# A change to a kernel

A Trainium2 kernel in Tile. Each change is traced through the code before it is run; then its result is given, and at the end why.

## The inputs

From the reference program:

~~~python
D_MODEL = 1024
BATCH = 1
SEQ = 512
DEPTH = 1
HEAD_DIM = 64
HEADS_PER_GROUP = 4
ATTN_PAIRS = ((128, 1), (512, 4), (2048, 16))
N_GROUPS = 3
N_ATTN_HEADS = N_GROUPS * HEADS_PER_GROUP
ATTN_WIDTH = N_ATTN_HEADS * HEAD_DIM
ATTN_OUT_WIDTH = HEADS_PER_GROUP * HEAD_DIM
ATTN_BLOCK = 128
ALIBI_MAX_EXP = 8.0
CONF_WIDTH = 768
CONF_KERNEL = 31
SC_WIDTH = 768
SC_KERNEL = 3
N_BRANCHES = 3
D_FF = 2816
FFN_KERNEL = 3
NORM_EPS = 1e-6
IN_WIDTHS = (ATTN_WIDTH, ATTN_WIDTH, ATTN_WIDTH, CONF_WIDTH, CONF_WIDTH, SC_WIDTH, SC_WIDTH, SC_WIDTH, N_BRANCHES * D_MODEL)
IN_WIDTH = 3 * ATTN_WIDTH + 2 * CONF_WIDTH + 3 * SC_WIDTH + N_BRANCHES * D_MODEL
kernel_name = 'hybrid_dilated_attn_conformer_shortconv_block'
_first_inputs = setup_inputs
_narrow_inputs = setup_inputs
~~~

The reference program's inputs, by name, type and shape:

~~~text
x: float32 [1, 512, 1024]
norm1_g: float32 [1, 1024]
w_in: float32 [1, 1024, 9216]
conf_dw_w: float32 [1, 31, 768]
conf_dw_b: float32 [1, 768]
conf_ln_g: float32 [1, 768]
conf_ln_b: float32 [1, 768]
w_conf_out: float32 [1, 768, 1024]
sc_dw_w: float32 [1, 3, 768]
w_sc_out: float32 [1, 768, 1024]
w_attn_out: float32 [1, 256, 1024]
w_o: float32 [1, 1024, 1024]
norm2_g: float32 [1, 1024]
w_up: float32 [1, 1024, 5632]
ffn_dw_w: float32 [1, 3, 5632]
w_down: float32 [1, 2816, 1024]
final_g: float32 [1024]
~~~

## The kernel

This version passes the check below.

~~~python
from collections import deque
from contextlib import ExitStack
import numpy as np
import concourse.bass as bass
import concourse.tile as tile
from concourse import mybir
from concourse._compat import with_exitstack
F32 = mybir.dt.float32
F32R = mybir.dt.float32r
AF = mybir.ActivationFunctionType
ALU = mybir.AluOpType
AX = mybir.AxisListType
P = 128
D = 1024
S = 512
KD = D // P
HEADS = 4
HD = 64
CONF = 768
KC = CONF // P
CONF_K = 31
DFF = 2816
KF = DFF // P
EPS = 1e-6
NEG = -1e30
N_HEADS_ALL = 12
UNIT = 8
N_UNITS = 1280
WARM = 10
EVERY = 1
GAP = 1
BUSY, FREE = 1.9, 3.0
G1, G2 = 0, 8
CW = 16
CB = CW + KC * CONF_K
LG = CB + KC
LB = LG + KC
SW = LB + KC
FW = SW + KC * 3
NPAR = FW + 2 * KF * 3
BRANCHES = (("w_sc_out", 2, KC), ("w_attn_out", 0, 2), ("w_conf_out", 1, KC))
def weight_units():
    aw = CONF // P
    a0, g0 = 18, 18 + aw
    b0, c0, x0 = 30, 36, 42
    gate0 = 48
    u = []
    for j in range(KC):
        for k in range(KD):
            u += [("w_in", k, a0 + j), ("w_in", k, g0 + j)]
    for g in range(3):
        for m in (0, 6):
            for p in range(2):
                u += [("w_in", k, m + 2 * g + p) for k in range(KD)]
        if g == 0:
            for k in range(KD):
                u += [("w_in", k, 12 + p) for p in range(2)]
    for k in range(KD):
        u += [("w_in", k, 14 + p) for p in range(4)]
    for j in range(KC):
        for m in (c0, x0, b0):
            u += [("w_in", k, m + j) for k in range(KD)]
    for name, br, n in BRANCHES:
        for s in range(KD + 1):
            if s < KD:
                u += [("w_in", k, gate0 + br * KD + s) for k in range(KD)]
            if s >= 1:
                u += [(name, k, s - 1) for k in range(n)]
    for j in range(KD):
        u += [("w_o", k, j) for k in range(KD)]
    for j in range(KF):
        for m in (j, KF + j):
            u += [("w_up", k, m) for k in range(KD)]
    for k in range(KF):
        u += [("w_down", k, c) for c in range(KD)]
    assert len(u) == N_UNITS
    return u
def score_bias():
    slopes = np.exp2(-8.0 * np.arange(1, N_HEADS_ALL + 1, dtype=np.float32) / np.float32(N_HEADS_ALL)).astype(np.float32)
    i = np.arange(P)
    out = np.zeros((4, P, 512), np.float32)
    q, k = i[:, None], np.arange(256)[None, :]
    steps = q + P - k
    ok = (steps >= 0) & (steps <= 128)
    for p in range(2):
        for h in range(2):
            b = np.where(ok, -(slopes[2 * p + h] * steps.astype(np.float32)), np.float32(NEG))
            out[p, :, h * 256 : (h + 1) * 256] = b
    s1 = i[:, None] - i[None, :]
    s2 = s1 // 4
    ok1 = (s1 >= 0) & (s1 <= 128)
    ok2 = (s1 >= 0) & (s2 <= 128) & (s1 % 4 == 0)
    for p in range(2):
        for h in range(2):
            b1 = np.where(ok1, -(slopes[4 + 2 * p + h] * (s1 * 4).astype(np.float32)), np.float32(NEG))
            b2 = np.where(ok2, -(slopes[8 + 2 * p + h] * (s2 * 16).astype(np.float32)), np.float32(NEG))
            out[2 + p, :, h * 256 : h * 256 + 128] = b1
            out[2 + p, :, h * 256 + 128 : (h + 1) * 256] = b2
    return out
def selector():
    s = np.zeros((4, 256), np.float32)
    for h in range(4):
        s[h, (h // 2) * 128 + (h % 2) * 64 : (h // 2) * 128 + (h % 2) * 64 + 64] = 1.0
    return s
@with_exitstack
def trunk(ctx: ExitStack, tc: tile.TileContext, xT, wts, par, bias, sel, ident, fg, out):
    nc = tc.nc
    cp = ctx.enter_context(tc.tile_pool(name="cp", bufs=1))
    wp = ctx.enter_context(tc.tile_pool(name="wp", bufs=3))
    tp = ctx.enter_context(tc.tile_pool(name="tp", bufs=62))
    sp = ctx.enter_context(tc.tile_pool(name="sp", bufs=2))
    pp = ctx.enter_context(tc.tile_pool(name="pp", bufs=8, space=bass.MemoryType.PSUM))
    V, A, T = nc.vector, nc.scalar, nc.tensor
    def t512(dt=F32, name="t", w=512):
        return tp.tile([P, w], dt, tag="t", name=name)
    def ps512(name="ps"):
        return pp.tile([P, 512], F32, tag="ps", name=name)
    chunks = {}
    def prep(c, pieces=1, load=True, work=True):
        n = UNIT * P // pieces
        cut = [slice(i * n, (i + 1) * n) for i in range(pieces)]
        if load:
            w32 = wp.tile([P, UNIT * P], F32, tag="w32", name=f"w32_{c}", bufs=4)
            hi = wp.tile([P, UNIT * P], F32R, tag="whi", name=f"whi_{c}", bufs=WB)
            lo = wp.tile([P, UNIT * P], F32R, tag="wlo", name=f"wlo_{c}", bufs=WB)
            for s in cut:
                nc.sync.dma_start(w32[:, s], wts[c][:, s])
            chunks[c] = (hi, lo)
            w32s[c] = w32
        if work:
            hi, lo = chunks[c]
            for s in cut:
                w_split(c, s)
    w32s = {}
    anchor = [None]
    def w_split(c, s):
        hi, lo = (q[:, s] for q in chunks[c])
        A.copy(hi, w32s[c][:, s])
        anchor[0] = V.tensor_tensor(out=lo, in0=w32s[c][:, s], in1=hi.bitcast(F32), op=ALU.subtract).ins
    WB = 4
    AHEAD = 2
    state = {"unit": 0, "prepped": 0}
    def take(n=1):
        u = state["unit"]
        c, o = divmod(u, UNIT)
        assert o + n <= UNIT
        while state["prepped"] <= min(c + AHEAD, N_UNITS // UNIT - 1):
            prep(state["prepped"])
            state["prepped"] += 1
        state["unit"] += n
        hi, lo = chunks[c]
        return hi[:, o * P : (o + n) * P], lo[:, o * P : (o + n) * P]
    def mm3(ps, w, x, first, last):
        T.matmul(ps, w[0], x[0], start=first, stop=False)
        T.matmul(ps, w[0], x[1], start=False, stop=False)
        T.matmul(ps, w[1], x[0], start=False, stop=last)
    ones32 = cp.tile([P, P], F32, name="ones32")
    V.memset(ones32, 1.0)
    ones = cp.tile([P, P], F32R, name="ones")
    A.copy(ones, ones32)
    zero = t512(F32R, "zero")
    V.memset(zero.bitcast(F32), 0.0)
    warm = ps512("warm")
    for _ in range(WARM):
        T.matmul(warm, zero[:, :P], zero, start=True, stop=True)
    par_sb = cp.tile([P, NPAR], F32, name="par_sb")
    def pc(i):
        return par_sb[:, i : i + 1]
    xts = [t512(name=f"xT{k}") for k in range(KD)]
    def load_x(k, eng=nc.sync):
        eng.dma_start(xts[k], xT[k])
    prep(0, 2, work=False)
    load_x(0, nc.scalar)
    nc.scalar.dma_start(par_sb, par)
    load_x(1)
    load_x(2)
    load_x(3)
    prep(1, 1, work=False)
    for k in range(4, KD):
        load_x(k)
    state["prepped"] = 2
    ident_sb = cp.tile([P, P], F32, name="ident_sb")
    nc.sync.dma_start(ident_sb, ident)
    sel32 = cp.tile([4, 256], F32, name="sel32")
    nc.sync.dma_start(sel32, sel)
    sel_sb = cp.tile([4, 256], F32R, name="sel_sb")
    def split(src, name, hi_scale=None):
        hi = t512(F32R, name + "h")
        lo = t512(F32R, name + "l")
        if hi_scale is None:
            A.copy(hi, src)
            V.tensor_tensor(out=lo, in0=src, in1=hi.bitcast(F32), op=ALU.subtract)
        else:
            A.activation(hi, src, AF.Copy, scale=hi_scale)
            V.scalar_tensor_tensor(out=lo, in0=src, scalar=hi_scale, in1=hi.bitcast(F32), op0=ALU.mult, op1=ALU.subtract)
        return hi, lo
    def tt(out, a, b, op):
        V.tensor_tensor(out=out, in0=a, in1=b, op=op)
    def sumup(parts, name):
        acc = t512(name=name + "acc")
        tt(acc, parts[0], parts[1], ALU.add)
        for q in parts[2:]:
            tt(acc, acc, q, ALU.add)
        return split(acc, name + "s")
    def colsum(hi, lo, name):
        ps = ps512(name + "ps")
        T.matmul(ps, ones, hi, start=True, stop=False)
        T.matmul(ps, ones, lo, start=False, stop=True)
        return ps
    def rsqrt_of(ps, n, name):
        a = t512(name=name + "a")
        V.tensor_scalar(out=a, in0=ps, scalar1=1.0 / n, scalar2=EPS, op0=ALU.mult, op1=ALU.add)
        y = t512(name=name + "y")
        A.activation(y, a, AF.Sqrt)
        r = t512(name=name + "r")
        V.reciprocal(out=r, in_=y)
        A.activation(y, r, AF.Square)
        V.scalar_tensor_tensor(out=y, in0=y, scalar=-0.5, in1=a, op0=ALU.mult, op1=ALU.mult)
        V.scalar_tensor_tensor(out=r, in0=y, scalar=1.5, in1=r, op0=ALU.add, op1=ALU.mult)
        return r
    class Queue:
        def __init__(self):
            self.q = deque()
        def add(self, fn, cost=0.7):
            self.q.append((cost, fn))
        credit = 0.0
        def run(self, budget):
            self.credit += budget
            while self.q and self.credit > 0:
                cost, fn = self.q.popleft()
                with tc.issue_after(anchor[0]):
                    fn()
                self.credit -= cost
        def drain(self):
            self.run(1e9)
    due = {}
    now = [0]
    starts = deque()
    def later(n, fn):
        due.setdefault(now[0] + n, []).append(fn)
    def slot():
        now[0] += 1
        for fn in due.pop(now[0], ()):
            fn()
        if starts and now[0] % EVERY == 0:
            starts.popleft()()
        conv.run(BUSY if due else FREE)
    xg = []
    for k in range(KD):
        w_split(k // 4, slice(k % 4 * 256, (k % 4 + 1) * 256))
        xg.append(split(xts[k], f"xg{k}", pc(G1 + k)))
    A.copy(sel_sb, sel32)
    box = {}
    def squares():
        sq = []
        for k in range(KD):
            q = t512(name=f"sq{k}")
            A.activation(q, xts[k], AF.Square)
            sq.append(q)
        return sumup(sq, "n1")
    def hn_of(k):
        def fn():
            y = t512(name=f"hy{k}")
            V.scalar_tensor_tensor(out=y, in0=xts[k], scalar=pc(G1 + k), in1=box["r1"], op0=ALU.mult, op1=ALU.mult)
            hn[k] = split(y, f"hn{k}")
        return fn
    hn = [None] * KD
    conv = Queue()
    apad = []
    cacc = [None] * KC
    def conf_in(j):
        pa, pg = ps512(f"pa{j}"), ps512(f"pg{j}")
        for k in range(KD):
            wa, wg = take(), take()
            mm3(pa, wa, xg[k], k == 0, k == KD - 1)
            mm3(pg, wg, xg[k], k == 0, k == KD - 1)
        return pa, pg
    def conf_gate(j, pa, pg):
        r1 = box["r1"]
        g = t512(name=f"cg{j}")
        tt(g, pg, r1, ALU.mult)
        A.activation(g, g, AF.Sigmoid)
        a = t512(name=f"ca{j}", w=512 + CONF_K - 1)
        V.memset(a[:, : CONF_K - 1], 0.0)
        av = a[:, CONF_K - 1 :]
        tt(av, pa, r1, ALU.mult)
        tt(av, av, g, ALU.mult)
        apad.append(a)
    def conv_tasks(j):
        def first():
            cacc[j] = t512(name=f"cc{j}")
            V.tensor_scalar(out=cacc[j], in0=apad[j][:, 0:512], scalar1=pc(CW + j * CONF_K), scalar2=pc(CB + j), op0=ALU.mult, op1=ALU.add)
        def tap(t):
            return lambda: V.scalar_tensor_tensor(
                out=cacc[j], in0=apad[j][:, t : t + 512], scalar=pc(CW + j * CONF_K + t), in1=cacc[j], op0=ALU.mult, op1=ALU.add
            )
        return [first] + [tap(t) for t in range(1, CONF_K)]
    conf = [None] * KC
    def ln_tasks():
        def mean_sum():
            parts = sumup(cacc, "lm")
            later(2, lambda: mean(parts))
        def mean(parts):
            ps = colsum(*parts, "lm")
            box["mu"] = t512(name="mu")
            A.activation(box["mu"], ps, AF.Copy, scale=1.0 / CONF)
            for i in range(3):
                later(1 + i, lambda i=i: centre(i))
        def centre(i):
            for j in (2 * i, 2 * i + 1):
                tt(cacc[j], cacc[j], box["mu"], ALU.subtract)
                q = t512(name=f"lq{j}")
                A.activation(q, cacc[j], AF.Square)
                box[f"lq{j}"] = q
            if i == 2:
                later(1, var_sum)
        def var_sum():
            parts = sumup([box[f"lq{j}"] for j in range(KC)], "lv")
            later(2, lambda: var(parts))
        def var(parts):
            box["lr"] = rsqrt_of(colsum(*parts, "lv"), CONF, "lv")
            for i in range(3):
                later(1 + i, lambda i=i: done(i))
        def done(i):
            for j in (2 * i, 2 * i + 1):
                tt(cacc[j], cacc[j], box["lr"], ALU.mult)
                y = t512(name=f"cy{j}")
                A.activation(y, cacc[j], AF.Silu, scale=pc(LG + j), bias=pc(LB + j))
                conf[j] = split(y, f"cf{j}")
        conv.add(mean_sum, 5)
    def perm(ap):
        return ap.rearrange("p (i c) -> p c i", c=4)
    def qk_tile(name, permuted):
        ps = ps512(name)
        for k in range(KD):
            mm3(ps, take(), hn[k], k == 0, k == KD - 1)
        hi, lo = t512(F32R, name + "h"), t512(F32R, name + "l")
        if permuted:
            v4 = lambda t: t.rearrange("p (c i) -> p c i", c=4)
            A.copy(v4(hi), perm(ps))
            tt(v4(lo), perm(ps), v4(hi.bitcast(F32)), ALU.subtract)
        else:
            A.copy(hi, ps)
            tt(lo, ps, hi.bitcast(F32), ALU.subtract)
        return hi, lo
    vt = {}
    U = {}
    stats = {}
    def v_tiles(s, n):
        pss = [ps512(f"pv{s}{t}") for t in range(4)]
        for k in range(KD):
            wh, wl = take(n // P)
            for t in range(4):
                if s == 0:
                    xh, xl = (q[:, t * P : (t + 1) * P] for q in hn[k])
                else:
                    xh, xl = (perm(q)[:, t] for q in hn[k])
                o = pss[t][:, :n]
                T.matmul(o, xh, wh, start=k == 0, stop=False)
                T.matmul(o, xl, wh, start=False, stop=False)
                T.matmul(o, xh, wl, start=False, stop=k == KD - 1)
            if k % (2 if s else 4) == 1 and k < KD - 1:
                slot()
        for t in range(4):
            ps = pss[t]
            hi, lo = t512(F32R, f"v{s}{t}h"), t512(F32R, f"v{s}{t}l")
            A.copy(hi[:, :n], ps[:, :n])
            tt(lo[:, :n], ps[:, :n], hi[:, :n].bitcast(F32), ALU.subtract)
            vt[s, t] = (hi, lo)
        slot()
    def block(s, t, p, qk, nm, l):
        n = 128 if (s == 0 and t == 0) else 256
        sc = t512(name=f"sc{s}{t}{p}")
        scv = sc[:, : 2 * n].rearrange("p (h k) -> p h k", h=2)
        bv = bias_sb[2 * s + p].rearrange("p (h k) -> p h k", h=2)[:, :, 256 - n :]
        for h in range(2):
            ps = ps512(f"psc{s}{t}{p}{h}")
            rows = slice(h * HD, (h + 1) * HD)
            qs = slice(t * P, (t + 1) * P)
            ks = slice(max(t - 1, 0) * P, (t + 1) * P) if s == 0 else qs
            for i, (q, k) in enumerate(qk):
                o = ps[:, :n] if s == 0 else ps[:, i * P : (i + 1) * P]
                qh, ql = q[p][0][rows, qs], q[p][1][rows, qs]
                kh, kl = k[p][0][rows, ks], k[p][1][rows, ks]
                T.matmul(o, qh, kh, start=True, stop=False)
                T.matmul(o, qh, kl, start=False, stop=False)
                T.matmul(o, ql, kh, start=False, stop=True)
            V.scalar_tensor_tensor(out=scv[:, h], in0=ps[:, :n], scalar=HD**-0.5, in1=bv[:, h], op0=ALU.mult, op1=ALU.add)
        c0 = t * 4 + p * 2
        V.tensor_reduce(out=nm[:, c0 : c0 + 2], in_=scv, op=ALU.max, axis=AX.X, negate=True)
        for h in range(2):
            A.activation(scv[:, h], scv[:, h], AF.Exp, bias=nm[:, c0 + h : c0 + h + 1], accum_out=l[:, c0 + h : c0 + h + 1])
        later(GAP, lambda: block_t(s, t, p, n, sc, scv))
    def block_t(s, t, p, n, sc, scv):
        pt = ps512(f"pt{s}{t}{p}")
        nb = n // P
        for h in range(2):
            for b in range(nb):
                T.transpose(pt[:, (b * 2 + h) * P : (b * 2 + h + 1) * P], scv[:, h, b * P : (b + 1) * P], ident_sb)
        w = nb * 256
        hi, lo = t512(F32R, f"pth{s}{t}{p}"), t512(F32R, f"ptl{s}{t}{p}")
        A.copy(hi[:, :w], pt[:, :w])
        tt(lo[:, :w], pt[:, :w], hi[:, :w].bitcast(F32), ALU.subtract)
        later(1, lambda: block_v(s, t, p, nb, hi, lo))
    def block_v(s, t, p, nb, hi, lo):
        po = ps512(f"po{s}{t}{p}")
        for b in range(nb):
            if s == 0:
                vv, co = vt[0, max(t - 1, 0) + b], p * P
            else:
                vv, co = vt[1, t], b * 256 + p * P
            vh, vl = (q[:, co : co + P] for q in vv)
            bs = slice(b * 256, (b + 1) * 256)
            T.matmul(po[:, :256], vh, hi[:, bs], start=b == 0, stop=False)
            T.matmul(po[:, :256], vh, lo[:, bs], start=False, stop=False)
            T.matmul(po[:, :256], vl, hi[:, bs], start=False, stop=b == nb - 1)
        for h in range(2):
            rows = slice(h * HD, (h + 1) * HD)
            if s == 0:
                A.copy(U[s, p][rows, t * P : (t + 1) * P], po[rows, h * P : (h + 1) * P])
            else:
                A.copy(perm(U[s, p][rows])[:, t], po[rows, h * P : (h + 1) * P])
        if (s, t, p) == (1, 3, 1):
            later(1, combine_rows)
    def attn_tasks(s, qk):
        nm = sp.tile([P, 16], F32, tag=f"nm{s}", name=f"nm{s}")
        l = sp.tile([P, 16], F32, tag=f"l{s}", name=f"l{s}")
        stats[s] = (nm, l)
        for p in range(2):
            U[s, p] = t512(name=f"U{s}{p}")
        for t in range(4):
            for p in range(2):
                starts.append(lambda t=t, p=p: block(s, t, p, qk, nm, l))
    oT = [None, None]
    def combine_rows():
        rows = {}
        for i, nm in enumerate(("m", "l")):
            for s in range(2):
                ps = ps512(f"st{nm}{s}")
                for t in range(4):
                    T.transpose(ps[0:4, t * P : (t + 1) * P], stats[s][i][:, t * 4 : (t + 1) * 4], ident_sb)
                r = t512(name=f"row{nm}{s}")[0:4]
                if s == 0:
                    A.copy(r, ps[0:4])
                else:
                    A.copy(perm(r), ps[0:4].rearrange("p (c i) -> p c i", c=4))
                rows[nm, s] = r
        mn = t512(name="mn")[0:4]
        tt(mn, rows["m", 0], rows["m", 1], ALU.min)
        e = {}
        den = t512(name="den")[0:4]
        for s in range(2):
            d = rows["m", s]
            tt(d, mn, d, ALU.subtract)
            A.activation(d, d, AF.Exp)
            e[s] = d
            tt(rows["l", s], rows["l", s], d, ALU.mult)
        tt(den, rows["l", 0], rows["l", 1], ALU.add)
        V.reciprocal(out=den, in_=den)
        f = {}
        for s in range(2):
            tt(e[s], e[s], den, ALU.mult)
            hi, lo = t512(F32R, f"fh{s}")[0:4], t512(F32R, f"fl{s}")[0:4]
            A.copy(hi, e[s])
            tt(lo, e[s], hi.bitcast(F32), ALU.subtract)
            f[s] = (hi, lo)
        for p in range(2):
            later(3 + p, lambda p=p: combine_out(f, p))
    def combine_out(f, p):
        if True:
            for s in range(2):
                ps = ps512(f"F{s}{p}")
                T.matmul(ps, sel_sb[:, p * P : (p + 1) * P], f[s][0], start=True, stop=False)
                T.matmul(ps, sel_sb[:, p * P : (p + 1) * P], f[s][1], start=False, stop=True)
                tt(U[s, p], ps, U[s, p], ALU.mult)
            tt(U[0, p], U[0, p], U[1, p], ALU.add)
            oT[p] = split(U[0, p], f"oT{p}")
    short = [None] * KC
    def sc_in(j):
        pt = []
        for n in "cxb":
            ps = ps512(f"p{n}{j}")
            for k in range(KD):
                mm3(ps, take(), hn[k], k == 0, k == KD - 1)
            slot()
            pt.append(ps)
            if n == "c":
                c = t512(name=f"sc_c{j}")
                A.copy(c, ps)
            elif n == "x":
                tt(c, ps, c, ALU.mult)
                y = t512(name=f"sc_y{j}")
                A.activation(y, c, AF.Copy, scale=pc(SW + 3 * j + 2))
                for t in (1, 0):
                    d = 2 - t
                    V.scalar_tensor_tensor(
                        out=y[:, d:], in0=c[:, : 512 - d], scalar=pc(SW + 3 * j + t), in1=y[:, d:], op0=ALU.mult, op1=ALU.add
                    )
            else:
                tt(y, ps, y, ALU.mult)
                short[j] = split(y, f"sh{j}")
    got = {}
    for j in range(KC):
        got[j] = conf_in(j)
        if j == 0:
            parts = squares()
            continue
        if j == 1:
            box["r1"] = rsqrt_of(colsum(*parts, "n1"), D, "n1")
        for i in (0, 1) if j == 1 else (j,):
            conf_gate(i, *got[i])
        if j < 5:
            for k in (2 * j - 2, 2 * j - 1):
                hn_of(k)()
        if j % 2 == 1:
            for a, b in zip(conv_tasks(j - 1), conv_tasks(j)):
                conv.add(a)
                conv.add(b)
        conv.run(2.1)
    ln_tasks()
    bias_sb = []
    for i in range(4):
        t = t512(name=f"bias{i}")
        nc.sync.dma_start(t, bias[i])
        bias_sb.append(t)
    def qk_pair(g):
        out = []
        for m in "qk":
            o = []
            for p in range(2):
                o.append(qk_tile(f"{m}{g}{p}", g > 0))
                slot()
            out.append(o)
        return out
    qk0 = qk_pair(0)
    v_tiles(0, 256)
    attn_tasks(0, [qk0])
    qk12 = [qk_pair(1), qk_pair(2)]
    v_tiles(1, 512)
    attn_tasks(1, qk12)
    for j in range(KC):
        sc_in(j)
    mixed = [None] * KD
    def gate(j, br):
        ps = ps512(f"gt{j}{br}")
        for k in range(KD):
            mm3(ps, take(), hn[k], k == 0, k == KD - 1)
        g = t512(name=f"sg{j}{br}")
        A.activation(g, ps, AF.Sigmoid)
        return g
    def merge(j, br, g):
        ps = ps512(f"mo{j}{br}")
        x = {0: oT, 1: conf, 2: short}[br]
        for k in range(len(x)):
            mm3(ps, take(), x[k], k == 0, k == len(x) - 1)
        tt(g, ps, g, ALU.mult)
        if mixed[j] is None:
            mixed[j] = g
        else:
            tt(mixed[j], mixed[j], g, ALU.add)
        if br == BRANCHES[-1][1]:
            mixed[j] = split(mixed[j], f"mx{j}")
    for _, br, n in BRANCHES:
        if br == 0:
            assert oT[1] is not None
        if br == 1:
            assert conf[-1] is not None
        for s in range(KD + 1):
            if s < KD:
                g = gate(s, br)
                slot()
            if s >= 1:
                merge(s - 1, br, before)
                if n > 2:
                    slot()
            before = g
    assert not due
    xr = []
    for k in range(KD):
        t = t512(name=f"xr{k}")
        nc.sync.dma_start(t, xT[k])
        xr.append(t)
    xg2 = []
    sq2 = []
    x1 = []
    for j in range(KD):
        ps = ps512(f"wo{j}")
        for k in range(KD):
            mm3(ps, take(), mixed[k], k == 0, k == KD - 1)
        tt(xr[j], ps, xr[j], ALU.add)
        x1.append(xr[j])
        xg2.append(split(xr[j], f"xh{j}", pc(G2 + j)))
        q = t512(name=f"s2{j}")
        A.activation(q, xr[j], AF.Square)
        sq2.append(q)
        if j == 1:
            acc2 = t512(name="acc2")
            tt(acc2, sq2[0], sq2[1], ALU.add)
        elif j > 1:
            tt(acc2, acc2, q, ALU.add)
    h2 = [None] * KD
    x1t = [[None, None] for _ in range(4)]
    n2s = split(acc2, "n2s")
    def norm2():
        hi, lo = n2s
        ps = ps512("n2ps")
        T.matmul(ps, ones, hi, start=True, stop=False)
        T.matmul(ps, ones, lo, start=False, stop=True)
        box["r2"] = rsqrt_of(ps, D, "n2")
    def h2_of(k):
        y = t512(name=f"h2y{k}")
        V.scalar_tensor_tensor(out=y, in0=x1[k], scalar=pc(G2 + k), in1=box["r2"], op0=ALU.mult, op1=ALU.mult)
        h2[k] = split(y, f"h2{k}")
    def x1_rows(t, hf):
        ps = ps512(f"xt{t}{hf}")
        for i in range(4):
            T.transpose(ps[:, i * P : (i + 1) * P], x1[hf * 4 + i][:, t * P : (t + 1) * P], ident_sb)
        o = t512(name=f"x1t{t}{hf}")
        A.copy(o, ps)
        x1t[t][hf] = o
    RAW = 3
    ff = [None] * KF
    def up_mm(j, m, x):
        ps = ps512(f"up{m}{j}")
        for k in range(KD):
            mm3(ps, take(), x[k], k == 0, k == KD - 1)
        return ps
    def up_conv(j, m, ps, raw):
        w = FW + 3 * (m * KF + j)
        c = t512(name=f"uc{m}{j}")
        if raw:
            u = t512(name=f"uu{m}{j}")
            tt(u, ps, box["r2"], ALU.mult)
            ps = u
        A.activation(c, ps, AF.Copy, scale=pc(w + 2))
        for t in (1, 0):
            d = 2 - t
            V.scalar_tensor_tensor(out=c[:, d:], in0=ps[:, : 512 - d], scalar=pc(w + t), in1=c[:, d:], op0=ALU.mult, op1=ALU.add)
        return c
    KEEP = 3
    def f_split(k, hf):
        hi = t512(F32R, f"fh{k}{hf}")
        s = slice(hf * 256, (hf + 1) * 256)
        A.copy(hi[:, :256], ff[k][:, s])
        lo = hi[:, 256:]
        tt(lo, ff[k][:, s], hi[:, :256].bitcast(F32), ALU.subtract)
        return hi[:, :256], lo
    order = list(range(KF - 1, KF - 1 - KEEP, -1)) + list(range(KF - KEEP))
    use = [(k, 0) for k in range(KF)] + [(k, 1) for k in order]
    parts = {}
    def f_parts(n):
        for i in range(len(parts), min(n + 3, len(use))):
            parts[i] = f_split(*use[i])
        return parts[n]
    for j in range(KF):
        raw = j < RAW
        pss = []
        for m in range(2):
            pss.append(up_mm(j, m, xg2 if raw else h2))
            if j == m == 0:
                norm2()
        cs = [up_conv(j, m, pss[m], raw) for m in range(2)]
        A.activation(cs[0], cs[0], AF.Silu)
        f = t512(name=f"ff{j}")
        tt(f, cs[0], cs[1], ALU.mult)
        ff[j] = f
        if j == KF - 2:
            f_parts(0)
        if j < RAW:
            for k in range(j * KD // RAW, (j + 1) * KD // RAW):
                h2_of(k)
        elif j < RAW + 8:
            x1_rows((j - RAW) // 2, (j - RAW) % 2)
    fg_sb = [t512(name=f"fg{h}") for h in range(2)]
    for h in range(2):
        nc.sync.dma_start(fg_sb[h], fg[:, h * 512 : (h + 1) * 512].broadcast_to([P, 512]))
    base = state["unit"] // UNIT
    state["unit"] = None
    def wd(k):
        c = base + k
        while state["prepped"] <= min(c + AHEAD, N_UNITS // UNIT - 1):
            prep(state["prepped"])
            state["prepped"] += 1
        return chunks[c]
    def down(ps, f, w, t, first, last, pieces, which):
        fh, fl = (q[:, t * P : (t + 1) * P] for q in f)
        for i in which:
            h, a, n = pieces[i]
            wh, wl = (q[:, h * 512 + a : h * 512 + a + n] for q in w)
            o = ps[i][:, :n]
            T.matmul(o, fh, wh, start=first, stop=False)
            T.matmul(o, fl, wh, start=False, stop=False)
            T.matmul(o, fh, wl, start=False, stop=last)
    def rows_of(t, sums):
        a = sp.tile([P, 1], F32, tag="fa", name=f"fa{t}")
        r = sp.tile([P, 1], F32, tag="fr", name=f"fr{t}")
        z = sp.tile([P, 1], F32, tag="fz", name=f"fz{t}")
        tt(a, sums[0], sums[1], ALU.add)
        for q in sums[2:]:
            tt(a, a, q, ALU.add)
        V.tensor_scalar(out=a, in0=a, scalar1=1.0 / D, scalar2=EPS, op0=ALU.mult, op1=ALU.add)
        A.activation(z, a, AF.Sqrt)
        V.reciprocal(out=r, in_=z)
        tt(z, r, r, ALU.mult)
        V.scalar_tensor_tensor(out=z, in0=z, scalar=-0.5, in1=a, op0=ALU.mult, op1=ALU.mult)
        V.scalar_tensor_tensor(out=r, in0=z, scalar=1.5, in1=r, op0=ALU.add, op1=ALU.mult)
        return r
    HALVES = ((0, 0, 512), (1, 0, 512))
    THIRDS = ((0, 0, 512), (1, 0, 256), (1, 256, 256))
    def residual(t, n, ps, piece):
        h, a, w = piece
        q = x1t[t][h][:, a : a + w]
        tt(q, ps[n][:, :w], q, ALU.add)
        ss = sp.tile([P, 1], F32, tag=f"ss{n}", name=f"ss{t}{n}")
        junk = t512(name=f"jk{t}{n}")
        A.activation(junk[:, :w], q, AF.Square, accum_out=ss)
        return ss
    def finish(t, sums, pieces):
        h = pieces[0][0]
        tt(x1t[t][h], x1t[t][h], fg_sb[h], ALU.mult)
        r = rows_of(t, sums)
        for n, (h, a, w) in enumerate(pieces):
            q, g = x1t[t][h][:, a : a + w], fg_sb[h][:, a : a + w]
            if n == 0:
                A.activation(q, q, AF.Copy, scale=r)
            else:
                V.scalar_tensor_tensor(out=q, in0=q, scalar=r, in1=g, op0=ALU.mult, op1=ALU.mult)
            c = h * 512 + a
            nc.sync.dma_start(out[t * P : (t + 1) * P, c : c + w], q)
    acc = [[ps512(f"dn{t}{h}") for h in range(2)] for t in range(2)]
    for k in range(KF):
        f, w = f_parts(k), wd(k)
        for t in range(2):
            down(acc[t], f, w, t, k == 0, k == KF - 1, HALVES, range(2))
    for t in range(2):
        finish(t, [residual(t, n, acc[t], x) for n, x in enumerate(HALVES)], HALVES)
    acc = [[ps512(f"dn{2 + t}{h}") for h in range(2 + t)] for t in range(2)]
    def again(i):
        if i < KF and i not in done:
            done.add(i)
            prep(base + order[i])
    done = set(range(KEEP))
    tail = []
    for i, k in enumerate(order):
        for n in range(i, i + AHEAD + 1):
            again(n)
        f, w = f_parts(KF + i), chunks[base + k]
        if i < KF - KEEP:
            for t in range(2):
                pieces = THIRDS if t else HALVES
                down(acc[t], f, w, t, i == 0, False, pieces, range(len(pieces)))
        else:
            tail.append((f, w))
    for t in range(2):
        sums = []
        pieces = THIRDS if t else HALVES
        for n, x in enumerate(pieces):
            for i, (f, w) in enumerate(tail):
                down(acc[t], f, w, t, False, i == KEEP - 1, pieces, (n,))
            sums.append(residual(2 + t, n, acc[t], x))
        finish(2 + t, sums, pieces)
def pack_weights(a):
    mats = {n: a[n][0] for n in ("w_in", "w_conf_out", "w_sc_out", "w_attn_out", "w_o", "w_up", "w_down")}
    units = weight_units()
    out = np.empty((N_UNITS // UNIT, P, UNIT, P), np.float32)
    for i, (m, k, c) in enumerate(units):
        out[i // UNIT, :, i % UNIT, :] = mats[m][k * P : (k + 1) * P, c * P : (c + 1) * P]
    return out.reshape(N_UNITS // UNIT, P, UNIT * P)
def pack_params(a):
    def rows(v):
        return np.asarray(v).reshape(-1, P).T
    def taps(w):
        k, c = w.shape
        return np.transpose(w.reshape(k, c // P, P), (2, 1, 0)).reshape(P, -1)
    cols = [
        rows(a["norm1_g"][0]),
        rows(a["norm2_g"][0]),
        taps(a["conf_dw_w"][0]),
        rows(a["conf_dw_b"][0]),
        rows(a["conf_ln_g"][0]),
        rows(a["conf_ln_b"][0]),
        taps(a["sc_dw_w"][0]),
        taps(a["ffn_dw_w"][0]),
    ]
    return np.ascontiguousarray(np.concatenate(cols, axis=1))
def kernel(**inputs):
    import concourse.bacc as bacc
    from concourse.bass_utils import run_bass_kernel_spmd
    a = {k: np.asarray(v) for k, v in inputs.items()}
    arrays = {
        "xT": np.ascontiguousarray(a["x"][0].T).reshape(KD, P, S),
        "wts": pack_weights(a),
        "par": pack_params(a),
        "bias": score_bias(),
        "sel": selector(),
        "ident": np.eye(P, dtype=np.float32),
        "fg": np.ascontiguousarray(a["final_g"]).reshape(1, D),
    }
    nc = bacc.Bacc("TRN2", target_bir_lowering=False, num_devices=1)
    args = [nc.dram_tensor(n, v.shape, F32, kind="ExternalInput").ap() for n, v in arrays.items()]
    out = nc.dram_tensor("out", (S, D), F32, kind="ExternalOutput").ap()
    with tile.TileContext(nc) as tc:
        trunk(tc, *args, out)
    r = run_bass_kernel_spmd(nc, [arrays], core_ids=[0])
    return r.results[0]["out"].reshape(1, S, D)
~~~

## The check

Each version is built for the chip and then run in the instruction-level simulator with its race detector on. The run must end, and the outputs must be finite and agree with the reference within bounds. A version can fail by a data race, a semaphore race, a deadlock, NaN or inf, wrong values, a read of memory that it has not written, or a refusal by the build. The simulator fills memory that was never written with NaN and refuses most reads of bytes that still belong to an earlier tile. Tile gives a tile its slot at its first write; tiles of one tag take their slots in the order in which the code first writes them, while other ready work may be reordered; a deadlock over slots is found when the kernel is built.

## Change 1, to the kernel above

~~~diff
--- before.py
+++ after.py
@@ -28,8 +28,11 @@
 N_UNITS = 1280
 WARM = 10
 EVERY = 1
-GAP = 1
-BUSY, FREE = 1.9, 3.0
+RAW = 3
+KEEP = 3
+CONV = 1.4
+GAP = 2
+BUSY, FREE = 2.2, 3.0
 G1, G2 = 0, 8
 CW = 16
 CB = CW + KC * CONF_K
@@ -107,8 +110,9 @@
     nc = tc.nc
     cp = ctx.enter_context(tc.tile_pool(name="cp", bufs=1))
     wp = ctx.enter_context(tc.tile_pool(name="wp", bufs=3))
-    tp = ctx.enter_context(tc.tile_pool(name="tp", bufs=62))
+    tp = ctx.enter_context(tc.tile_pool(name="tp", bufs=56))
     sp = ctx.enter_context(tc.tile_pool(name="sp", bufs=2))
+    kp = ctx.enter_context(tc.tile_pool(name="kp", bufs=8))
     pp = ctx.enter_context(tc.tile_pool(name="pp", bufs=8, space=bass.MemoryType.PSUM))
     V, A, T = nc.vector, nc.scalar, nc.tensor
     def t512(dt=F32, name="t", w=512):
@@ -116,21 +120,20 @@
     def ps512(name="ps"):
         return pp.tile([P, 512], F32, tag="ps", name=name)
     chunks = {}
-    def prep(c, pieces=1, load=True, work=True):
-        n = UNIT * P // pieces
-        cut = [slice(i * n, (i + 1) * n) for i in range(pieces)]
-        if load:
-            w32 = wp.tile([P, UNIT * P], F32, tag="w32", name=f"w32_{c}", bufs=4)
+    def prep(c, load=((0, UNIT * P),), work=True):
+        if c not in chunks:
+            w32s[c] = wp.tile([P, UNIT * P], F32, tag="w32", name=f"w32_{c}", bufs=4)
             hi = wp.tile([P, UNIT * P], F32R, tag="whi", name=f"whi_{c}", bufs=WB)
             lo = wp.tile([P, UNIT * P], F32R, tag="wlo", name=f"wlo_{c}", bufs=WB)
-            for s in cut:
-                nc.sync.dma_start(w32[:, s], wts[c][:, s])
             chunks[c] = (hi, lo)
-            w32s[c] = w32
+        for a, b in load:
+            nc.sync.dma_start(w32s[c][:, a:b], wts[c][:, a:b])
         if work:
-            hi, lo = chunks[c]
-            for s in cut:
-                w_split(c, s)
+            with ExitStack() as order:
+                if c == 2:
+                    for q in last:
+                        order.enter_context(tc.issue_after(q))
+                w_split(c, slice(0, UNIT * P))
     w32s = {}
     anchor = [None]
     def w_split(c, s):
@@ -167,32 +170,31 @@
     def pc(i):
         return par_sb[:, i : i + 1]
     xts = [t512(name=f"xT{k}") for k in range(KD)]
-    def load_x(k, eng=nc.sync):
-        eng.dma_start(xts[k], xT[k])
-    prep(0, 2, work=False)
-    load_x(0, nc.scalar)
-    nc.scalar.dma_start(par_sb, par)
-    load_x(1)
-    load_x(2)
-    load_x(3)
-    prep(1, 1, work=False)
-    for k in range(4, KD):
-        load_x(k)
+    prep(0, work=False, load=((0, 256),))
+    nc.sync.dma_start(xts[0], xT[0])
+    nc.sync.dma_start(par_sb[:, :CW], par[:, :CW])
+    prep(0, work=False, load=((256, 1024),))
+    for k in range(1, 4):
+        nc.sync.dma_start(xts[k], xT[k])
+    for h in range(2):
+        prep(1, work=False, load=((h * 512, h * 512 + 512),))
+        for k in range(4 + 2 * h, 6 + 2 * h):
+            nc.sync.dma_start(xts[k], xT[k])
+    nc.sync.dma_start(par_sb[:, CW:], par[:, CW:])
     state["prepped"] = 2
     ident_sb = cp.tile([P, P], F32, name="ident_sb")
-    nc.sync.dma_start(ident_sb, ident)
     sel32 = cp.tile([4, 256], F32, name="sel32")
-    nc.sync.dma_start(sel32, sel)
     sel_sb = cp.tile([4, 256], F32R, name="sel_sb")
-    def split(src, name, hi_scale=None):
-        hi = t512(F32R, name + "h")
-        lo = t512(F32R, name + "l")
+    last = []
+    def split(src, name, hi_scale=None, into=None):
+        hi, lo = into or (t512(F32R, name + "h"), t512(F32R, name + "l"))
         if hi_scale is None:
             A.copy(hi, src)
             V.tensor_tensor(out=lo, in0=src, in1=hi.bitcast(F32), op=ALU.subtract)
         else:
-            A.activation(hi, src, AF.Copy, scale=hi_scale)
-            V.scalar_tensor_tensor(out=lo, in0=src, scalar=hi_scale, in1=hi.bitcast(F32), op0=ALU.mult, op1=ALU.subtract)
+            a = A.activation(hi, src, AF.Copy, scale=hi_scale)
+            b = V.scalar_tensor_tensor(out=lo, in0=src, scalar=hi_scale, in1=hi.bitcast(F32), op0=ALU.mult, op1=ALU.subtract)
+            last[:] = [a.ins, b.ins]
         return hi, lo
     def tt(out, a, b, op):
         V.tensor_tensor(out=out, in0=a, in1=b, op=op)
@@ -247,9 +249,11 @@
         conv.run(BUSY if due else FREE)
     xg = []
     for k in range(KD):
-        w_split(k // 4, slice(k % 4 * 256, (k % 4 + 1) * 256))
-        xg.append(split(xts[k], f"xg{k}", pc(G1 + k)))
-    A.copy(sel_sb, sel32)
+        with ExitStack() as order:
+            for q in last:
+                order.enter_context(tc.issue_after(q))
+            w_split(k // 4, slice(k % 4 * 256, (k % 4 + 1) * 256))
+            xg.append(split(xts[k], f"xg{k}", pc(G1 + k)))
     box = {}
     def squares():
         sq = []
@@ -343,6 +347,20 @@
             A.copy(hi, ps)
             tt(lo, ps, hi.bitcast(F32), ALU.subtract)
         return hi, lo
+    def k_blocks(name):
+        hi, lo = (kp.tile([P, 1024], F32R, tag="kb", name=name + n) for n in "hl")
+        v = lambda q, h: q[h * HD : (h + 1) * HD].rearrange("p (t h i) -> p t h i", t=4, h=2)
+        for q in (hi, lo):
+            for h in range(2):
+                nc.gpsimd.memset(v(q.bitcast(F32), h)[:, :, 1 - h], 0.0)
+        ps = ps512(name)
+        for k in range(KD):
+            mm3(ps, take(), hn[k], k == 0, k == KD - 1)
+        for h in range(2):
+            src = perm(ps[h * HD : (h + 1) * HD])
+            A.copy(v(hi, h)[:, :, h], src)
+            tt(v(lo, h)[:, :, h], src, v(hi.bitcast(F32), h)[:, :, h], ALU.subtract)
+        return hi, lo
     vt = {}
     U = {}
     stats = {}
@@ -373,19 +391,25 @@
         sc = t512(name=f"sc{s}{t}{p}")
         scv = sc[:, : 2 * n].rearrange("p (h k) -> p h k", h=2)
         bv = bias_sb[2 * s + p].rearrange("p (h k) -> p h k", h=2)[:, :, 256 - n :]
-        for h in range(2):
-            ps = ps512(f"psc{s}{t}{p}{h}")
-            rows = slice(h * HD, (h + 1) * HD)
-            qs = slice(t * P, (t + 1) * P)
-            ks = slice(max(t - 1, 0) * P, (t + 1) * P) if s == 0 else qs
-            for i, (q, k) in enumerate(qk):
-                o = ps[:, :n] if s == 0 else ps[:, i * P : (i + 1) * P]
-                qh, ql = q[p][0][rows, qs], q[p][1][rows, qs]
-                kh, kl = k[p][0][rows, ks], k[p][1][rows, ks]
-                T.matmul(o, qh, kh, start=True, stop=False)
-                T.matmul(o, qh, kl, start=False, stop=False)
-                T.matmul(o, ql, kh, start=False, stop=True)
-            V.scalar_tensor_tensor(out=scv[:, h], in0=ps[:, :n], scalar=HD**-0.5, in1=bv[:, h], op0=ALU.mult, op1=ALU.add)
+        qs = slice(t * P, (t + 1) * P)
+        def scores(o, x, y):
+            T.matmul(o, x[0], y[0], start=True, stop=False)
+            T.matmul(o, x[0], y[1], start=False, stop=False)
+            T.matmul(o, x[1], y[0], start=False, stop=True)
+        if s == 0:
+            q, k = qk[0]
+            ks = slice(max(t - 1, 0) * P, (t + 1) * P)
+            for h in range(2):
+                ps = ps512(f"psc{s}{t}{p}{h}")
+                rows = slice(h * HD, (h + 1) * HD)
+                scores(ps[:, :n], [x[rows, qs] for x in q[p]], [x[rows, ks] for x in k[p]])
+                V.scalar_tensor_tensor(out=scv[:, h], in0=ps[:, :n], scalar=HD**-0.5, in1=bv[:, h], op0=ALU.mult, op1=ALU.add)
+        else:
+            ps = ps512(f"psc{s}{t}{p}")
+            for g, (q, k) in enumerate(qk):
+                o = ps.rearrange("p (h g i) -> p g h i", h=2, g=2)[:, g]
+                scores(o, [x[:, qs] for x in q[p]], [x[:, t * 256 : (t + 1) * 256] for x in k[p]])
+            V.scalar_tensor_tensor(out=sc, in0=ps, scalar=HD**-0.5, in1=bias_sb[2 * s + p], op0=ALU.mult, op1=ALU.add)
         c0 = t * 4 + p * 2
         V.tensor_reduce(out=nm[:, c0 : c0 + 2], in_=scv, op=ALU.max, axis=AX.X, negate=True)
         for h in range(2):
@@ -516,8 +540,11 @@
             for a, b in zip(conv_tasks(j - 1), conv_tasks(j)):
                 conv.add(a)
                 conv.add(b)
-        conv.run(2.1)
+        conv.run(CONV)
     ln_tasks()
+    nc.sync.dma_start(ident_sb, ident)
+    nc.sync.dma_start(sel32, sel)
+    A.copy(sel_sb, sel32)
     bias_sb = []
     for i in range(4):
         t = t512(name=f"bias{i}")
@@ -528,7 +555,7 @@
         for m in "qk":
             o = []
             for p in range(2):
-                o.append(qk_tile(f"{m}{g}{p}", g > 0))
+                o.append(k_blocks(f"kb{g}{p}") if m == "k" and g else qk_tile(f"{m}{g}{p}", g > 0))
                 slot()
             out.append(o)
         return out
@@ -618,7 +645,6 @@
         o = t512(name=f"x1t{t}{hf}")
         A.copy(o, ps)
         x1t[t][hf] = o
-    RAW = 3
     ff = [None] * KF
     def up_mm(j, m, x):
         ps = ps512(f"up{m}{j}")
@@ -637,21 +663,13 @@
             d = 2 - t
             V.scalar_tensor_tensor(out=c[:, d:], in0=ps[:, : 512 - d], scalar=pc(w + t), in1=c[:, d:], op0=ALU.mult, op1=ALU.add)
         return c
-    KEEP = 3
-    def f_split(k, hf):
-        hi = t512(F32R, f"fh{k}{hf}")
-        s = slice(hf * 256, (hf + 1) * 256)
-        A.copy(hi[:, :256], ff[k][:, s])
-        lo = hi[:, 256:]
-        tt(lo, ff[k][:, s], hi[:, :256].bitcast(F32), ALU.subtract)
-        return hi[:, :256], lo
-    order = list(range(KF - 1, KF - 1 - KEEP, -1)) + list(range(KF - KEEP))
-    use = [(k, 0) for k in range(KF)] + [(k, 1) for k in order]
+    def f_split(k):
+        if k < 8:
+            both = kp.tile([P, 1024], F32R, tag="kb", name=f"fb{k}")
+            parts[k] = split(ff[k], None, into=(both[:, :512], both[:, 512:]))
+        else:
+            parts[k] = split(ff[k], f"fh{k}")
     parts = {}
-    def f_parts(n):
-        for i in range(len(parts), min(n + 3, len(use))):
-            parts[i] = f_split(*use[i])
-        return parts[n]
     for j in range(KF):
         raw = j < RAW
         pss = []
@@ -659,45 +677,44 @@
             pss.append(up_mm(j, m, xg2 if raw else h2))
             if j == m == 0:
                 norm2()
+                for k in range(KD):
+                    h2_of(k)
         cs = [up_conv(j, m, pss[m], raw) for m in range(2)]
         A.activation(cs[0], cs[0], AF.Silu)
         f = t512(name=f"ff{j}")
         tt(f, cs[0], cs[1], ALU.mult)
         ff[j] = f
         if j == KF - 2:
-            f_parts(0)
-        if j < RAW:
-            for k in range(j * KD // RAW, (j + 1) * KD // RAW):
-                h2_of(k)
-        elif j < RAW + 8:
+            for k in range(3):
+                f_split(k)
+        if RAW <= j < RAW + 8:
             x1_rows((j - RAW) // 2, (j - RAW) % 2)
     fg_sb = [t512(name=f"fg{h}") for h in range(2)]
     for h in range(2):
         nc.sync.dma_start(fg_sb[h], fg[:, h * 512 : (h + 1) * 512].broadcast_to([P, 512]))
     base = state["unit"] // UNIT
-    state["unit"] = None
     def wd(k):
         c = base + k
         while state["prepped"] <= min(c + AHEAD, N_UNITS // UNIT - 1):
             prep(state["prepped"])
             state["prepped"] += 1
         return chunks[c]
-    def down(ps, f, w, t, first, last, pieces, which):
-        fh, fl = (q[:, t * P : (t + 1) * P] for q in f)
-        for i in which:
-            h, a, n = pieces[i]
-            wh, wl = (q[:, h * 512 + a : h * 512 + a + n] for q in w)
-            o = ps[i][:, :n]
-            T.matmul(o, fh, wh, start=first, stop=False)
+    acc = {}
+    def down(k, t, halves=(0, 1)):
+        fh, fl = (q[:, t * P : (t + 1) * P] for q in parts[k])
+        for h in halves:
+            if k == 0:
+                acc[t, h] = ps512(f"dn{t}{h}")
+            o = acc[t, h]
+            wh, wl = (q[:, h * 512 : (h + 1) * 512] for q in wd(k))
+            T.matmul(o, fh, wh, start=k == 0, stop=False)
             T.matmul(o, fl, wh, start=False, stop=False)
-            T.matmul(o, fh, wl, start=False, stop=last)
+            T.matmul(o, fh, wl, start=False, stop=k == KF - 1)
     def rows_of(t, sums):
         a = sp.tile([P, 1], F32, tag="fa", name=f"fa{t}")
         r = sp.tile([P, 1], F32, tag="fr", name=f"fr{t}")
         z = sp.tile([P, 1], F32, tag="fz", name=f"fz{t}")
         tt(a, sums[0], sums[1], ALU.add)
-        for q in sums[2:]:
-            tt(a, a, q, ALU.add)
         V.tensor_scalar(out=a, in0=a, scalar1=1.0 / D, scalar2=EPS, op0=ALU.mult, op1=ALU.add)
         A.activation(z, a, AF.Sqrt)
         V.reciprocal(out=r, in_=z)
@@ -705,60 +722,37 @@
         V.scalar_tensor_tensor(out=z, in0=z, scalar=-0.5, in1=a, op0=ALU.mult, op1=ALU.mult)
         V.scalar_tensor_tensor(out=r, in0=z, scalar=1.5, in1=r, op0=ALU.add, op1=ALU.mult)
         return r
-    HALVES = ((0, 0, 512), (1, 0, 512))
-    THIRDS = ((0, 0, 512), (1, 0, 256), (1, 256, 256))
-    def residual(t, n, ps, piece):
-        h, a, w = piece
-        q = x1t[t][h][:, a : a + w]
-        tt(q, ps[n][:, :w], q, ALU.add)
-        ss = sp.tile([P, 1], F32, tag=f"ss{n}", name=f"ss{t}{n}")
-        junk = t512(name=f"jk{t}{n}")
-        A.activation(junk[:, :w], q, AF.Square, accum_out=ss)
+    def residual(t, h):
+        q = x1t[t][h]
+        tt(q, acc[t, h], q, ALU.add)
+        ss = sp.tile([P, 1], F32, tag=f"ss{h}", name=f"ss{t}{h}")
+        junk = t512(name=f"jk{t}{h}")
+        A.activation(junk, q, AF.Square, accum_out=ss)
         return ss
-    def finish(t, sums, pieces):
-        h = pieces[0][0]
-        tt(x1t[t][h], x1t[t][h], fg_sb[h], ALU.mult)
+    def finish(t, sums):
+        y = x1t[t]
+        nc.gpsimd.tensor_tensor(out=y[0], in0=y[0], in1=fg_sb[0], op=ALU.mult)
         r = rows_of(t, sums)
-        for n, (h, a, w) in enumerate(pieces):
-            q, g = x1t[t][h][:, a : a + w], fg_sb[h][:, a : a + w]
-            if n == 0:
-                A.activation(q, q, AF.Copy, scale=r)
-            else:
-                V.scalar_tensor_tensor(out=q, in0=q, scalar=r, in1=g, op0=ALU.mult, op1=ALU.mult)
-            c = h * 512 + a
-            nc.sync.dma_start(out[t * P : (t + 1) * P, c : c + w], q)
-    acc = [[ps512(f"dn{t}{h}") for h in range(2)] for t in range(2)]
-    for k in range(KF):
-        f, w = f_parts(k), wd(k)
-        for t in range(2):
-            down(acc[t], f, w, t, k == 0, k == KF - 1, HALVES, range(2))
-    for t in range(2):
-        finish(t, [residual(t, n, acc[t], x) for n, x in enumerate(HALVES)], HALVES)
-    acc = [[ps512(f"dn{2 + t}{h}") for h in range(2 + t)] for t in range(2)]
-    def again(i):
-        if i < KF and i not in done:
-            done.add(i)
-            prep(base + order[i])
-    done = set(range(KEEP))
-    tail = []
-    for i, k in enumerate(order):
-        for n in range(i, i + AHEAD + 1):
-            again(n)
-        f, w = f_parts(KF + i), chunks[base + k]
-        if i < KF - KEEP:
-            for t in range(2):
-                pieces = THIRDS if t else HALVES
-                down(acc[t], f, w, t, i == 0, False, pieces, range(len(pieces)))
-        else:
-            tail.append((f, w))
-    for t in range(2):
+        V.scalar_tensor_tensor(out=y[1], in0=y[1], scalar=r, in1=fg_sb[1], op0=ALU.mult, op1=ALU.mult)
+        A.activation(y[0], y[0], AF.Copy, scale=r)
+        for h in range(2):
+            nc.sync.dma_start(out[t * P : (t + 1) * P, h * 512 : (h + 1) * 512], y[h])
+    for k in range(3, KF):
+        f_split(k)
+    for t in ((0, 1), (2, 3)):
+        for k in range(2):
+            for i in t:
+                down(k, i)
+    for k in range(2, KF - KEEP):
+        for t in range(4):
+            down(k, t)
+    for t in range(4):
         sums = []
-        pieces = THIRDS if t else HALVES
-        for n, x in enumerate(pieces):
-            for i, (f, w) in enumerate(tail):
-                down(acc[t], f, w, t, False, i == KEEP - 1, pieces, (n,))
-            sums.append(residual(2 + t, n, acc[t], x))
-        finish(2 + t, sums, pieces)
+        for h in range(2):
+            for k in range(KF - KEEP, KF):
+                down(k, t, (h,))
+            sums.append(residual(t, h))
+        finish(t, sums)
 def pack_weights(a):
     mats = {n: a[n][0] for n in ("w_in", "w_conf_out", "w_sc_out", "w_attn_out", "w_o", "w_up", "w_down")}
     units = weight_units()
~~~

### Trace

1. Hunks in order.
- Constants: `RAW`, `KEEP`, `CONV = 1.4`, `GAP = 2`, `BUSY = 2.2`.
- Pools: `tp` 62 to 56 slots; new `kp`, 8 buffers of `[P, 1024]`.
- `prep`: loads in pieces; chunk 2's split is ordered after `last`.
- Start loads: reordered, `par_sb` in two DMAs; `ident` and `sel` loads and the `sel_sb` copy move after `ln_tasks()`.
- `split`: `into`, `last`.
- `k_blocks`: zero-padded K tiles for groups 1 and 2, tag `kb`.
- `block`: for s=1, one bank and a 128-row contraction.
- FFN: `h2_of` for all k right after `norm2`; `f_split` makes whole-width pairs.
- Down projection: eight accumulators, one pass over the weights; `finish` uses GpSimd.

2. Does SBUF fit? A `tp` slot is 542*4 = 2168, padded to 2176; 56 give 121856. `kp` is 8*4096 = 32768. The three weight tags are 12*4096 = 49152. `cp`: 512+512+1504 (370 floats padded)+512+1024+1024 = 5088. `sp`: four stat tags of 64 B and five small ones of 32 B, two buffers each, 832. The sum is 209696 against about 208 KiB (224 KiB less the 16 KiB scratch, as the Trainium skill's SBUF page states). It fits with about 3,100 bytes over.

3. Start. Chunk 0 gets columns 0:256 and then 256:1024; the second call finds `c in chunks` and makes no new tile. Chunk 1 gets two halves. The xg loop splits chunk 0 for k=0..3 and chunk 1 for k=4..7, 256 columns each, so all 1024 are covered. `pc(G1 + k)` and `pc(G2 + k)` lie below CW=16; the other columns come by the second DMA before conv. `last` is empty at k=0 and holds earlier instructions after that, so each added edge points backwards and no cycle arises. When `prep(2)` runs, `last` is xg7's pair.

4. Are `ident_sb` and `sel_sb` written before use? Their writes are traced before `qk_pair(0)`; `block_t` and `combine_out` come later. Closed.

5. `k_blocks`. View v gives `[64, 4, 2, 128]`. For row half h, `memset` fills `[:, :, 1 - h]` and the copies fill `[:, :, h]`, from `perm` shaped `[64, 4, 128]`. Every byte of both tiles is written, hi and lo alike. GpSimd touches only SBUF; the subtraction has one PSUM input and one SBUF input. Eight tiles fill eight `kb` slots: 2 groups, 2 p, hi and lo.

6. Scores for s=1. Query columns `qs` are class t of the permuted query; `x[:, t * 256 : (t + 1) * 256]` is [head 0 | head 1], each zero in the other head's rows. The 128-row product thus gives both heads. Output `[:, g]` of `(h g i)` lands at h*256 + g*128 + i, which matches `score_bias`: group 1 at 0:128 and group 2 at 128:256 of each head half. Group g=1 starts after g=0 has ended in the same bank; `first_mm` clears bits and not data, so g=0 survives. The output has free shape (2,128) and the moving operand 256: 256 elements each, inside one bank. The printed lines do not show whether the builder compares shapes; a doubt remains.

7. Does the slower conv still meet `assert conf[-1] is not None`? There are 186 taps at 0.7, or 130.2. The conf loop gives 5*1.4 = 7 and slots 1-7 give 21: 28. Slots 8-17 at 2.2 and 18-19 at 3.0 reach 56. Slots 20-34 at 2.2 reach 89, slot 35 makes 92. At 3.0 a slot, slot 48 reaches 131, so `mean_sum` runs there. Mean falls at 50, centre at 51-53, `var_sum` 54, var 56, done 57-59. Branch 1 begins after slot 61, and `combine_out` ran at 34 and 35. Both asserts hold, and `due` is empty at the end.

8. Do 56 slots deadlock? The tight point is `q2p1` before slot 13. Live: hn 16, apad 6, cacc 2, bias 4, qk0 8, vt0 8, q1 and q2p0 6, U 2, scores of blocks 11 and 12 (2), pt of block 10 (2): 56, all full. The next first write is `q2p1` hi. Without allocating in `tp`, block 11's transposes can run (PSUM only) and free one slot; `block_v` of block 10 writes the already placed U and frees two. These serve hi, lo and pth11. For ptl11, block 12's transposes can free a slot; their bank comes after psc13 (two) and kb20 in tag order. Held banks are pt11, the two psc13 and pt12, four of eight, and kb20 empties into `kp`. So sc12 is freed and ptl11 gets its slot.

9. Next, sc13: `block_v` of block 11 frees its pair and vt[0,0], four slots, which serve sc13, pth12, ptl12 and sc14. Then qk0's p=0 tiles (4) go after block 14's matmuls, and apad 0 and 1 go when the first 62 taps end at about slot 14. Pressure falls. The path rests on ready work overtaking a blocked first write, which the check's text permits.

10. Other peaks of `tp`: slot 27 about 53 (hn 16, conv 8, bias 2, q12 8, vt1 4, U 4, short 4, c 1, scores and pt 4, and little more). Slot 53: hn 16, cacc 6, short 12, oT 4, mixed 8, mu 1, lq 6 = 53. FFN j=2: x1 8, xg2 16, h2 16, r2 1, ff and temporaries about 7 = 48. At j=20: h2 16, x1t 8, ff 21, temporaries 2. The tail has 28 split tiles, x1t 8 and fg 2. All stay below 56.

11. `f_split`: k=0..7 take the eight `kb` slots, whose K readers ended at slot 27. With `into`, `name + "h"` is not evaluated for None. `parts` is the fresh dict when called; no name is read unset.

12. Down projection. Eight accumulators take all eight banks; no other PSUM tile is made afterwards, and `x1_rows` ends at j=10. `base` is 1104/8 = 138. During k=0,1 chunks 138..141 are held, four slots, and chunk 138 is still there for t=2,3. `wd(2)` asks for 142 after chunk 138's last use. The tail uses 157..159, all resident among 156..159. Each group starts at k=0 and stops at k=21, in its own bank.

13. `finish`: the GpSimd product reads and writes SBUF only. Square of `y[0]` is traced before the product, so the sum of squares is of the plain residual. `y[0]` becomes x*g*r, `y[1]` x*r*g.

14. Weighing. No certain fault was met. The riskiest new access is the K block read over all 128 rows, closed by the `memset` of `[:, :, 1 - h]`; the riskiest resource is the 56-slot tag at slot 13, closed by transposes that free scores. The strided matmul output is a smaller doubt about the build. The forecast is a pass, with deadlock the likeliest failure.

Verdict before the run: it passes the check (chance of passing: 77 in 100).

### Result

The version passed the check.

## Why change 1 passed

A near version deadlocked:

~~~text
DeadlockException: Deadlock detected!
Tile pth011_1345 (needed by I-1347, InstTensorCopy from kernel.py::426) is waiting for a slot of tag 't' of pool 'tp' (bufs=52); all of that tag's slots are held by U00_996, U01_997, bias0_687, bias1_689, bias2_691, bias3_693, ca2_429, ca3_512, ca4_595, ca5_678, cc0_360, cc1_362, hn0h_350, hn0l_351, hn1h_356, hn1l_357, hn2h_435, hn2l_436, hn3h_441, hn3l_442, hn4h_518, hn4l_519, hn5h_524, hn5l_525, hn6h_601, hn6l_602, hn7h_607, hn7l_608, k00h_805, k00l_806, k01h_844, k01l_845, q00h_726, q00l_727, q01h_766, q01l_767, q10h_1029, q10l_1030, q11h_1081, q11l_1082, q20h_1269, q20l_1270, q21h_1336, q2 [cut]
[cut]
~~~

From that version to this one:

~~~diff
--- before.py
+++ after.py
@@ -111,5 +111,5 @@
     cp = ctx.enter_context(tc.tile_pool(name="cp", bufs=1))
     wp = ctx.enter_context(tc.tile_pool(name="wp", bufs=3))
-    tp = ctx.enter_context(tc.tile_pool(name="tp", bufs=52))
+    tp = ctx.enter_context(tc.tile_pool(name="tp", bufs=56))
     sp = ctx.enter_context(tc.tile_pool(name="sp", bufs=2))
     kp = ctx.enter_context(tc.tile_pool(name="kp", bufs=8))
~~~

The place likeliest to break is tag `t` around slot 13. `GAP = 2` makes `block_t` of s=0, t=1, p=1 write its pair there, after all q tiles of groups 1 and 2 have been written.

In the near version, whose only differing line is `bufs=52`, `pth011` waits and every slot is held. The printed holders number 43: 16 hn, 2 U, 4 bias, 4 ca, 2 cc, 4 k0, 4 q0 and 7 of q1 and q2; the rest is cut. Likely the other nine are `q21l` and the eight `vt` tiles of s=0, which makes 52. None can go first: hn, bias, cc, k0, q0, q1, q2, U and the other `vt` tiles are read by later work that itself stands behind `pth011` for a slot or a bank, `vt[0, 0]` by this same block's `block_v`, and ca2 to ca5 by taps whose `cc` tiles are first written later.

`bufs=56` leaves four slots over those 52. `pth011` and `ptl011` take two; `block_v` then frees them and `vt[0, 0]`, four slots for `sc021` and what follows.

The deciding rule comes from the check's text: slots of a tag go in the order of first writes, while other ready work may overtake. The message agrees: `ca0` and `ca1` are gone, although their last taps are queued at slot 14.

On a chip. No chip run of this version is shown, and a pass in the simulator leaves that open.

The trace in hindsight. Step 8 decided it, with step 9: it found the tight tag and the same pair, pth11, at which the near version stuck. Its 52 without scores and pt tiles is recounted: 16+6+2+4+8+8+6+2. With q21 in and ca0, ca1 out it is again 52, the near version's whole pool. The pass settles step 6's doubt about the `(h g i)` output for the build and the simulator, and step 9's reliance on ready work overtaking a blocked first write. Step 10's peaks are approximate sums, but no deadlock arose there.

To carry over. When a change shrinks a shared tag and delays its consumers, as `bufs` and `GAP` do here, count the tiles that cannot be released before the next first write, and check that the slots left over let that block finish.
